# A change to a kernel

A Trainium2 kernel in raw Bass. Each change is traced through the code before it is run; then its result is given, and at the end why.

## The inputs

From the reference program:

~~~python
D_MODEL = 1024
BATCH = 1
SEQ = 1024
DEPTH = 1
N_META = 16
GLA_WIDTH = D_MODEL // 2
GLA_HEADS = 4
GLA_DV = GLA_WIDTH // GLA_HEADS
GLA_DK = GLA_DV // 2
GLA_QK = GLA_HEADS * GLA_DK
GATE_RANK = 16
GATE_NORM = 16.0
CHUNK = 64
SUB = 16
CONV_CH = D_MODEL - GLA_WIDTH
CONV_K = 3
D_FF = 4 * D_MODEL
EPS = 1e-6
PROJ_SIZES = (GLA_QK, GLA_QK, GLA_WIDTH, GLA_WIDTH, GATE_RANK, CONV_CH, CONV_CH, CONV_CH)
PROJ_WIDTH = 2 * GLA_QK + 2 * GLA_WIDTH + GATE_RANK + 3 * CONV_CH
_first_inputs = first_inputs
_narrow_inputs = first_inputs
HEAD_DIM = 64
W_FOX = (D_MODEL * 3 // 8) // HEAD_DIM * HEAD_DIM
N_HEADS_FOX = W_FOX // HEAD_DIM
CONV_CH_2 = D_MODEL // 4
W_DIL = D_MODEL - W_FOX - CONV_CH_2
N_HEADS_DIL = W_DIL // HEAD_DIM
DILATION_PAIRS = ((128, 1), (512, 4), (2048, 16))
CONV_K_2 = 31
FFN_CONV_K = 3
D_FF_2 = ((8 * D_MODEL // 3 + 127) // 128) * 128
Q_BLOCK = 128
OFF_QA = 0
OFF_KA = OFF_QA + W_FOX
OFF_VA = OFF_KA + W_FOX
OFF_FA = OFF_VA + W_FOX
def setup_inputs(seed=0):
    out = dict(first_inputs(seed))
    for name, value in second_inputs(seed + 1).items():
        if name != "x":
            out[name + "_2"] = value
    for name, value in third_inputs(seed + 2).items():
        if name != "x":
            out[name + "_3"] = value
    return out
def setup_inputs(seed=0):
    import zlib
    import numpy as np
    out = dict(_drawn_inputs(seed))
    spreads = {}
    factors = {'norm1_pre_3': 3.638, 'norm1_post_3': 3.91, 'b_pool_3': 3.636}
    for name, (base, spread) in spreads.items():
        noise = np.random.default_rng([zlib.crc32(name.encode()), seed]).standard_normal(out[name].shape)
        drawn = base * np.exp(spread * noise) if base else spread * noise
        out[name] = jnp.asarray(drawn.astype(out[name].dtype))
    for name, factor in factors.items():
        out[name] = (out[name] * factor).astype(out[name].dtype)
    return out
~~~

## The kernel

This version passes the check below. Parts that the changes do not touch are left out, as marked.

~~~python
from contextlib import ExitStack
import numpy as np
import concourse.bass as bass
from concourse import mybir
F = mybir.dt.float32
R = mybir.dt.float32r
BF = mybir.dt.bfloat16
U8 = mybir.dt.uint8
ALU = mybir.AluOpType
ACT = mybir.ActivationFunctionType
AX = mybir.AxisListType
MUL, ADD, SUB, MAX, MIN = ALU.mult, ALU.add, ALU.subtract, ALU.max, ALU.min
P = 128
S = 1024
NMETA = 16
EPS = 1e-6
FF2 = 2816
NPAIR = FF2 // 128
ADAS = [[2 * n, 2 * n + 1] if n < 8 else [n + 8] if n < 24 else [2 * n - 16, 2 * n - 15] if n < 32 else [] for n in range(40)]
assert sum(ADAS, []) == list(range(48))
# ... lines 21 to 27 stand in the diff
ROW_AT = [n for n in range(2, 62) if n < 5 or 14 <= n < 53 and (n - 14) % 12 < 3
          or n >= 18 and (n - 18) % 12 in range(1, 7) or n == 61]
assert len(EARLY) + len(ROW_AT) == 44
LEVELS = (64, 32, 16, 8, 4, 2, 1)
NEG = -1e30
W2 = 6
COLS = {}
def _columns():
    at = 0
    for name, n in (("norm_mix", 8), ("norm_mlp", 8), ("norm_final", 8), ("b_gate", 2), ("gla_norm", 1),
                    ("conv1", 12), ("ln1", 8), ("ln2", 8), ("g_final", 8), ("fox", 3), ("dil", 3),
                    ("conv2", 62), ("conv2_b", 2), ("cn_g", 2), ("cn_b", 2), ("ffn_w", 132), ("ffn_b", 44),
                    ("b_ada", 48), ("n1pre", 8), ("n1post", 8), ("n2pre", 8), ("n2post", 8),
                    ("pscale", 4), ("b_pool", 4), ("b_forget", 1), ("c", 8), ("rcnt", 64)):
        COLS[name] = (at, n)
        at += n
    return at
NCOL = _columns()
class Count:
    def __init__(self, sem, step=1):
        self.sem, self.step, self.n, self.at = sem, step, 0, {}
    def inc(self, *names):
        self.n += self.step
        for name in names:
            assert self.at.get(name, self.n) == self.n, name
            self.at[name] = self.n
        return self.sem, self.step
    def __call__(self, name):
        return self.sem, self.at[name]
    def now(self):
        return self.sem, self.n
class Waits:
    def __init__(self, e):
        self.e, self.passed = e, {}
    def wait_ge(self, sem, value):
        if value > self.passed.get(sem.name, 0):
            self.passed[sem.name] = value
            self.e.wait_ge(sem, value)
class Tally:
    def _none(self, *a, **k):
        return self
    matmul = transpose = activation = tensor_tensor = tensor_scalar = scalar_tensor_tensor = _none
    tensor_copy = memset = reciprocal = tensor_tensor_scan = copy_predicated = tensor_reduce = _none
    tensor_tensor_reduce = bn_stats = bn_aggr = dma_start = wait_ge = then_inc = _none
class Draft(Count):
    def __call__(self, name):
        return self.sem, self.at.get(name, self.step)
def v3(ap, n):
    return ap.rearrange("p (a b) -> p a b", a=n)
def half(hf):
    return slice(512 * hf, 512 * hf + 512)
def blk(c):
    return slice(P * c, P * c + P)
def stream(d):
    wl = [("gr", d["w_gr"], True)]
    def plan(name, ap, split=True):
        wl.append((name, ap, split))
    def mlp(up, dn, name_up, name_dn, sizes, pairs=False, aux=(), aux_at=()):
        first = [sum(sizes[:g]) for g in range(len(sizes))]
        done = [0]
        def extra():
            n, done[0] = done[0], done[0] + 1
            if n in aux_at:
                plan(*aux[aux_at.index(n)], split=False)
        def ups(g):
            for j in range(sizes[g]):
                m = first[g] + j
                if pairs:
                    plan(f"{name_up}a{m}", d[up][m])
                    plan(f"{name_up}b{m}", d[up][NPAIR + m])
                else:
                    plan(f"{name_up}{m}", d[up][m])
                extra()
        ups(0)
        for g in range(len(sizes)):
            if g + 1 < len(sizes):
                ups(g + 1)
            for m in range(8):
                plan(f"{name_dn}{g}_{m}", d[dn][m, :, first[g] * P:(first[g] + sizes[g]) * P])
                extra()
# ... lines 108 to 142 left out
    phases("w_fc1", "w_fc2", "fa1_")
# ... lines 144 to 195 left out
def build(nc, d, out):
    ctx = ExitStack()
    with ctx:
# ... lines 199 to 329 left out
        widx = {name: i for i, (name, ap, sp_) in enumerate(wl)}
# ... lines 331 to 337 left out
        OAT = {"p4": GO, "p7": GO + 16384, "p5": GO + 32768, "p6": GO + 49152}
# ... lines 339 to 344 left out
        def whi_of(name):
            n = int(np.prod(wl[widx[name]][1].shape[1:]))
# ... lines 347 to 353 left out
        def wlo_of(name):
            n = int(np.prod(wl[widx[name]][1].shape[1:]))
            return wlo[widx[name] % 4][:, 0:n]
        def raw_of(name):
            n = int(np.prod(wl[widx[name]][1].shape[1:]))
            return raw[widx[name] % 4][:, 0:n]
        def pair_of(t, n):
            return (f"{t}{2 * n}", f"{t}{2 * n + 1}")
        def part(t, n, p):
            a, b = pair_of(t, n)
            if p in ("p5", "p6", "p3"):
                i = ("p5", "p6", "p3").index(p) + 3 * (n % 2)
                return (HXF[:, i, half(1)], HH[:, i, half(1)]) if i < 4 else (HF[:, i - 4, half(1)], HL[:, i - 4, half(1)])
            name, h = {"p1": (a, 0), "p2": (a, 1), "p7": (b, 0), "p4": (b, 1)}[p]
# ... lines 368 to 376 left out
        WAS = {t: [f"{t}{f}" for f in range(2 * ORD[t]) if f"{t}{f}" in ridx][-2:] for t in DN}
# ... lines 378 to 380 left out
        def hidden(t, n):
            i = (n - ORD[t]) % 2
            return TB[2 * i], TB[2 * i + 1]
        def earlier(t, n, hf):
            m = ORD[t]
# ... lines 386 to 388 left out
        def last_tx(t):
            return dma["h0" if ORD[t] == 2 else "h2"](f"{t}h 28" if ORD[t] == 2 else f"{t}h 30")
# ... lines 391 to 397 left out
        def following(t, n):
            return widx["{}{}_{}".format(DN[t], *divmod(n + 1, 8))]
# ... lines 400 to 469 left out
        def tensor(e):
# ... lines 471 to 496 left out
            def begin(name, hi, lo, toks, nk, k0=0, m=P, ks=None, between=None):
# ... lines 498 to 503 left out
                def step(n):
# ... lines 505 to 525 left out
                    elif n == 3 and name in [pair_of(t, ORD[t] - 1)[1] for t in DN]:
# ... lines 527 to 550 left out
            def fast(t, n):
                bx, bz, by, bw = corners(t, n)
                bank = {"p1": bx, "p2": bx, "p5": bz, "p3": bz, "p6": by, "p7": by, "p4": bw}
                for j, p in enumerate(PARTS):
# ... lines 555 to 557 left out
                    elif p == "p7":
# ... lines 559 to 561 left out
                    elif n > ORD[t]:
                        q.wait_ge(*dv({"p1": f"{t}c11 {n - 1}", "p5": f"{t}c12a {n - 1}", "p6": f"{t}u3 {n - 1}", "p4": f"{t}c21a {n - 1}"}[p]))
                    wh, wl_ = wh_of(t, 7 * (n - ORD[t]) + j), part(t, n, p)[1]
                    for k in range(4):
                        if n == ORD[t] and p in OAT:
                            q.wait_ge(*either(f"{t}o{p[1]}l {k}"))
                        hi, lo = operand(p, k)
                        e.matmul(bank[p], wh[:, blk(k)], hi, start=k == 0 and p not in ("p2", "p7", "p3"), stop=False, skip_group_check=True)
                        e.matmul(bank[p], wh[:, blk(k)], lo, start=False, stop=False, skip_group_check=True)
                        i = e.matmul(bank[p], wl_[:, blk(k)], hi, start=False, stop=k == 3, skip_group_check=True)
                    freed_ = {"p2": pair_of(t, n)[:1], "p7": pair_of(t, n)[1:]}.get(p, ())
                    i.then_inc(*pe.inc(f"{t}{n} {p}", *freed_))
            def fast_all(t):
                take(t + " xz")
                take(t + " yw")
                for n in range(ORD[t], 16):
# ... lines 578 to 1102 left out
            for f in range(4, 2 * ORD["fa1_"]):
                job(f"fa1_{f}", hhs, hls, lambda k: [], 8)
            fast_all("fa1_")
            for n in range(37):
                down("fa1_", n)
# ... lines 1108 to 1115 left out
        def scalar(e):
# ... lines 1117 to 1120 left out
            def highs(upto):
                while todo and widx[todo[0]] <= upto:
                    name = todo.pop(0)
                    q.wait_ge(*dma[f"w{widx[name] % 4}"](name))
                    t = "up" if name[:2] == "dn" else "fa1_"
                    if name == "fa1_1":
                        q.wait_ge(*dv("zu3"))
                    elif name == "fa1_3":
                        q.wait_ge(*pe("sp3"))
                    elif name == "fa2_4_7":
                        q.wait_ge(*pe("fa2_3_7"))
                    elif name in SPLIT:
                        q.wait_ge(*pe(f"{t}14 p6"))
                    elif name in ("dn0_1", "dn0_2", "fa2_0_1", "fa2_0_2"):
                        q.wait_ge(*pe(f"{t}15 p3"))
                    elif name in ("fdn0_6", "fupa6"):
                        q.wait_ge(*pe("fdn0_3" if name == "fdn0_6" else "fdn0_4"))
                    elif ridx[name] >= 2:
                        q.wait_ge(*pe(ring[ridx[name] - 2]))
                    e.activation(whi_of(name), v3(raw_of(name), 2) if name in SPLIT else raw_of(name), ACT.Copy).then_inc(*ac.inc("hi " + name))
            def behind(name):
                highs(widx[name] + 2)
# ... lines 1143 to 1199 left out
            def operands2(t, i):
                for p in ("p6", "p4", "p7"):
                    high(f"{t}o{p[1]}h {i}", OF[p][:, i, :], OH[p][:, i, :], dv(f"{t}o{p[1]}f {i}"))
            def fast_hi(t, w):
                n, p = w // 7 + ORD[t], PARTS[w % 7]
                a, b = pair_of(t, n)
                if p in ("p1", "p2"):
                    q.wait_ge(*dma[f"w{widx[a] % 4}"](a))
                elif p == "p4":
                    q.wait_ge(*dma[f"w{widx[b] % 4}"](b))
                else:
                    q.wait_ge(*dv(f"{t}s{p[1]} {n}"))
                if w > 3:
                    q.wait_ge(*pe(f"{t}{(w - 4) // 7 + ORD[t]} {PARTS[(w - 4) % 7]}"))
                else:
                    q.wait_ge(*pe(WAS[t][w // 2]))
                e.activation(wh_of(t, w), part(t, n, p)[0], ACT.Copy).then_inc(*ac.inc(f"{t}hi {n} {p}"))
# ... lines 1217 to 1231 left out
            def fast_all(t, bias=None):
                for w in range(2 if bias else 0, 4):
                    fast_hi(t, w)
                m = ORD[t]
                for n in range(m, 16):
                    for j in range(7):
                        if 0 < 7 * (n - m) + j < 7 * (16 - m) - 3:
                            fast_hi(t, 7 * (n - m) + j + 3)
# ... lines 1240 to 1245 left out
                        if (n, j) == (15, 1):
                            highs(following(t, -1))
                        elif (n, j) == (15, 4):
                            for k in range(8):
                                q.wait_ge(*pe(f"{t}15 p4" if k < 4 else f"{t}15 p7"))
                                high_down(t, k, k, 0)
                highs(following(t, 0))
                fast_square(t, 15, 1, bias)
                fast_square(t, 15, 0, bias)
            def down(t, n):
                if n < 39:
                    highs(following(t, n))
                elif t == "up":
                    highs(widx["gg0"])
# ... lines 1260 to 1263 left out
            highs(0)
# ... lines 1265 to 1267 left out
            highs(1)
# ... lines 1269 to 1381 left out
            highs(widx["up2"])
# ... lines 1383 to 1385 left out
            highs(widx["up3"])
            fast_all("up")
            def after_row(name):
                i = widx[name] + 1
                if i < len(wl) and not wl[i][2]:
                    highs(i + 2)
# ... lines 1392 to 1649 left out
                    behind(f"zu{m}")
                if m == 0:
                    yb(3)
                gelu(f"zu{m}", UU[:, m, :], pbias[:, m:m + 1])
            for k in (1, 2):
                high(f"y3h{k}", UU[:, k, :], HH[:, k, :], dv(f"uu{k}"))
            behind("zu3")
            high("y3h3", UU[:, 3, :], HH[:, 3, :], dv("uu3"))
            def mixed(m, hf=None):
                h = slice(0, S) if hf is None else half(hf)
                tag = "" if hf is None else f" h{hf}"
                o_ = ps[slot[f"wo3{m}"]][:, h]
                q.wait_ge(*pe(f"wo3{m} h0" if hf == 0 else f"wo3{m}"))
                if m > 2 and hf != 1:
                    q.wait_ge(*dv(f"nm acc{m - 2}" if m < 7 else "nm acc5"))
                t = T[(m - 1) % 2] if m else T[2]
                e.activation(t[:, h], o_, ACT.Square).then_inc(*ac.inc(f"nm sq{m}{tag}"))
                e.activation(MIX[:, m, h], o_, ACT.Copy, scale=gains[:, 8 + m:9 + m]).then_inc(*ac.inc(f"mix{m}{tag}", *([] if hf == 0 else [f"free wo3{m}"])))
            def root_half(n, hf, at_):
                q.wait_ge(*pe(f"{n} ss{hf}"))
                e.activation(rms[:, 4 * hf:4 * hf + 4], misc[:, at_:at_ + 4], ACT.Sqrt, scale=1.0 / 1024, bias=epsc[:]).then_inc(*ac.inc(f"{n} sd h{hf}"))
            for m in range(6):
                behind(f"wo3{m}")
                if m == 0:
                    q.wait_ge(*dv("y3l2"))
                    q.wait_ge(*po("y3l3"))
                    q.wait_ge(*dv("uu3"))
                mixed(m)
            mixed(6, 0)
            mixed(7, 0)
            root_half("nm", 0, 512)
            mixed(6, 1)
            behind("wo36")
            highs(widx["fa1_1"])
            done = 0
            for hf in range(2):
                h = half(hf)
                for k in range(8):
                    high(f"hh6 {k} {hf}", X[:, k, h], HH[:, k, h], either(f"x6 {k} {hf}"), pe("wo37"), scale=gains[:, 16 + k:17 + k])
                    if (k, hf) == (1, 0):
                        mixed(7, 1)
                        highs(widx["fa1_2"])
                    elif (k, hf) == (5, 0):
                        root_half("nm", 1, 512)
                    elif (k, hf) == (7, 0):
                        highs(widx["fa1_3"])
                    elif (k, hf) == (7, 1):
                        root_half("nx", 0, 0)
                    t = T[(k - 1) % 2] if k else T[2]
                    if k == 0:
                        q.wait_ge(*pe(f"nm ss{hf}"))
                    elif k > 2:
                        q.wait_ge(*either(f"nx acc{k - 2} h{hf}"))
                    else:
                        q.wait_ge(*dv(f"nm acc7 h{hf}"))
                    e.activation(t[:, h], X[:, k, h], ACT.Square).then_inc(*ac.inc(f"nx sq{k} h{hf}"))
            q.wait_ge(*pe("fa1_0"))
            q.wait_ge(*dv("nx acc7 h1"))
            e.activation(T[0][:], ps[slot["fa1_0"]][:], ACT.Copy).then_inc(*ac.inc("fa1_c0", "free fa1_0"))
            root_half("nx", 1, 512)
            for i in range(4):
                high(f"fa1_o5f {i}", OF["p5"][:, i, :], OF["p5"][:, i, :], dv(f"fa1_o5d {i}"), scale=gains[:, 16 + i:17 + i])
            for hf in range(2):
                q.wait_ge(*pe(f"nx sp{hf}"))
                if hf == 0:
                    q.wait_ge(*pe("fa1_1"))
                e.activation(RT[:, half(hf)], misc[:, half(hf)], ACT.Copy).then_inc(*ac.inc("nx rt" if hf else "nx rt0"))
            def on_last7(m):
                square("nf", m, X[:, m, :], dv(f"fa2_ x4 {m}"), *([spilled("fa1_", f) for f in (28, 29, 30, 31)] if m == 0 else []))
                e.activation(X[:, m, :], X[:, m, :], ACT.Copy, scale=gains[:, 24 + m:25 + m]).then_inc(*ac.inc(f"xg {m}"))
            def relu(f):
                q.wait_ge(*dv(f"fa1_t{f}"))
                e.activation(T[f % 3][:], T[f % 3][:], ACT.Relu, bias=bias7(f)).then_inc(*ac.inc(f"fa1_r{f}"))
            def bias7(f):
                return pbias[:, 12 + f:13 + f]
            def fa1_square(f):
                q.wait_ge(*ac(f"fa1_r{f}"))
                e.activation(T[f % 3][:], T[f % 3][:], ACT.Square).then_inc(*ac.inc(f"fa1_s{f}"))
            for f in range(3):
                relu(f)
# ... lines 1730 to 1751 stand in the diff
                down("fa1_", n)
                if g == 0:
                    q.wait_ge(*pe(f"fa2_0_{j}"))
                    q.wait_ge(*dma[f"x{j}"]("spill2"))
                    q.wait_ge(*dv("nx acc7 h1"))
                    e.activation(X[:, j, :], ps[slot[f"fa2_0_{j}"]][:], ACT.Copy).then_inc(*ac.inc(f"fa2_ x0 {j}", f"free fa2_0_{j}"))
                elif g == 4 and 0 < j < 6:
                    on_last7(j - 1)
            for hf in range(2):
                h = half(hf)
                for m in (5, 6, 7):
                    q.wait_ge(*dv(f"fa2_ x4 {m} h{hf}"))
                    q.wait_ge(*dv(f"nf acc{m - 2}" if m < 7 else f"nf acc5 h{hf}"))
                    e.activation(T[(m - 1) % 2][:, h], X[:, m, h], ACT.Square).then_inc(*ac.inc(f"nf sq{m} h{hf}"))
                    e.activation(X[:, m, h], X[:, m, h], ACT.Copy, scale=gains[:, 24 + m:25 + m]).then_inc(*ac.inc(f"xg {m} h{hf}"))
                root_half("nf", hf, 512)
        def vector(e):
            q = Waits(e)
            def tt(o, a, b, op, *names):
                e.tensor_tensor(o, a, b, op).then_inc(*dv.inc(*names))
            def stt(o, a, s_, b, op0, op1, *names):
                e.scalar_tensor_tensor(out=o, in0=a, scalar=s_, in1=b, op0=op0, op1=op1).then_inc(*dv.inc(*names))
            def copy(o, a, *names):
                e.tensor_copy(o, a).then_inc(*dv.inc(*names))
            def by_rt(g, dst, *names):
                q.wait_ge(*pe(g))
                e.tensor_tensor(dst, ps[slot[g]][:], RT[:], MUL).then_inc(*dv.inc("free " + g, *names))
            def low(n, x, g, hi, dst):
                q.wait_ge(*ac(n.replace("hl", "hh")))
                e.scalar_tensor_tensor(out=dst, in0=x, scalar=g, in1=hi.bitcast(F), op0=MUL, op1=SUB).then_inc(*dv.inc(n))
            def square_sum(n, k):
                if k == 0:
                    return
                q.wait_ge(*ac(f"{n} sq{k}"))
                if k > 1:
                    q.wait_ge(*either(f"{n} acc{k - 1}"))
                e.tensor_tensor(T[2][:], T[2][:], T[(k - 1) % 2][:], ADD).then_inc(*dv.inc(f"{n} acc{k}"))
            def square_sums(n, k, g2):
                q.wait_ge(*ac(f"{n} sq{k}"))
                if k == 0:
                    e.tensor_scalar(T[1][:], T[2][:], g2, None, MUL).then_inc(*dv.inc(f"{n} accb0"))
                else:
                    x = ps[slot[n + " sq"]][:]
                    q.wait_ge(*dv(f"{n} accb{k - 1}"))
                    tt(T[2][:], x, T[2][:], ADD, f"{n} acc{k}")
                    stt(T[1][:], x, g2, T[1][:], MUL, ADD, f"{n} accb{k}", *((f"free {n} sq",) if k == 7 else ()))
            def factors(n, double=False):
                s1, r1, s2_, r2, r12 = (rms[:, 8 * i:8 * i + 8] for i in range(5))
                q.wait_ge(*ac(n + " sd"))
                e.reciprocal(r1, s1).then_inc(*dv.inc(n + " r1"))
                q.wait_ge(*dv.now())
                if double:
                    tt(s2_, r1, r1, MUL, n + " r1r1")
                    q.wait_ge(*pe(n + " ssb"))
                    q.wait_ge(*dv.now())
                    tt(s2_, s2_, misc[:, 520:528], MUL, n + " s2")
                    q.wait_ge(*ac(n + " sd2"))
                    e.reciprocal(r2, s2_).then_inc(*dv.inc(n + " r2"))
                    q.wait_ge(*dv.now())
                    tt(r12, r1, r2, MUL, n + " r12")
            def log_min(n, zs, bias, o_min, *names):
                q.wait_ge(*ac(n + " abs"))
                e.tensor_scalar(o_min, zs, bias, 0.0, ADD, MIN).then_inc(*dv.inc(*names))
            def log_sum(n, o_min, o_abs):
                q.wait_ge(*ac(n + " ln"))
                q.wait_ge(*dv.now())
                tt(o_abs, o_min, o_abs, SUB, n + " log")
            e.memset(ones[:], 1.0).then_inc(*dv.inc("ones"))
            e.memset(epsc[:], EPS).then_inc(*dv.inc("epsc"))
            e.memset(onec[:], 1.0).then_inc(*dv.inc("onec"))
            q.wait_ge(*dma["const"]("ident"))
            copy(identb[:], ident[:], "consts")
            q.wait_ge(*dv.now())
            tt(gprod[:, 0:8], col("norm_final", 0, 8), col("ln1", 0, 8), MUL, "gprod")
            tt(gsq[:, 0:8], col("norm_final", 0, 8), col("norm_final", 0, 8), MUL, "gsq3")
            tt(gsq[:, 8:16], col("g_final", 0, 8), col("g_final", 0, 8), MUL, "gsq5")
            q.wait_ge(*dma["meta"]("meta"))
            for k in range(8):
                i = e.tensor_scalar(TM[:, k, :], XM[:, k, :], col("norm_mix", k), None, MUL)
            i.then_inc(*dv.inc("tm"))
# ... lines 1832 to 1984 left out
            def operands2(t, i, g):
                x = X[:, i + 4, :]
                q.wait_ge(*ac(f"{t}o5f {i}"))
                stt(OF["p6"][:, i, :], x[:, half(1)], g(i + 4), OF["p5"][:, i, :], MUL, SUB, f"{t}o6f {i}")
                q.wait_ge(*dv.now())
                stt(OF["p4"][:, i, :], x[:, half(0)], g(i + 4), OF["p6"][:, i, :], MUL, SUB, f"{t}o4f {i}")
                stt(OF["p7"][:, i, :], X[:, i, half(0)], g(i), OF["p6"][:, i, :], MUL, SUB, f"{t}o7f {i}")
            def operand_lows(t, i):
                for p, tok in (("p5", f"{t}o6f {i}"), ("p6", f"{t}o7f {i}"), ("p4", f"{t}o4f {i}"), ("p7", f"{t}o7f {i}")):
# ... lines 1994 to 1996 left out
            def drain(t, f, bias):
                x = T[f % 3]
                q.wait_ge(*pe(f"{t}{f}"))
                if f > 2:
                    q.wait_ge(*spilled(t, f - 3))
                if bias and f == 0:
                    q.wait_ge(*ac("fa1_c0"))
                    tt(x[:], x[:], RT[:], MUL, "fa1_t0")
                elif bias:
                    tt(x[:], ps[slot[f"{t}{f}"]][:], RT[:], MUL, f"{t}t{f}", f"free {t}{f}")
                else:
                    stt(x[:], ps[slot[f"{t}{f}"]][:], 0.0, RT[:], MAX, MUL, f"{t}t{f}", f"free {t}{f}")
                    q.wait_ge(*dv.now())
                    tt(x[:], x[:], x[:], MUL, f"{t}s{f}")
            def fast_sums(t, n):
                a, b = pair_of(t, n)
                q.wait_ge(*dma[f"w{widx[a] % 4}"](a))
                q.wait_ge(*dma[f"w{widx[b] % 4}"](b))
                q.wait_ge(*pe(f"{t}{n - 2} p3" if n > ORD[t] + 1 else pair_of(t, ORD[t] - 1)[1] + " half"))
                a1, a2, b1, b2 = raw_of(a)[:, half(0)], raw_of(a)[:, half(1)], raw_of(b)[:, half(0)], raw_of(b)[:, half(1)]
                s1, s2, s3 = (part(t, n, p)[0] for p in ("p5", "p6", "p3"))
                tt(s1, b1, b2, ADD, f"{t}s5 {n}")
                tt(b1, b1, a1, SUB, f"{t}s7 {n}")
                q.wait_ge(*dv(f"{t}s5 {n}"))
                tt(s2, s1, a1, SUB, f"{t}s6 {n}")
                q.wait_ge(*dv.now())
                tt(s3, a2, s2, SUB, f"{t}s3 {n}")
# ... lines 2024 to 2028 left out
            def fast_step(t, n, p, bias):
# ... lines 2030 to 2032 left out
                if p == "p6":
                    q.wait_ge(*ac(f"{t}s {n}"))
                    if n > ORD[t]:
                        q.wait_ge(*spilled(t, earlier(t, n, 0)))
                    tt(ha[:, 1, :], hb[:, 1, :], by, ADD, f"{t}u2 {n}")
                elif p == "p7":
# ... lines 2039 to 2045 left out
                elif p == "p4":
# ... lines 2047 to 2056 left out
            def fast_all(t, bias=False):
                for n in range(ORD[t], 16):
                    if n < 15:
                        fast_sums(t, n + 1)
                    fast_step(t, n, "p6", bias)
                    fast_step(t, n, "p7", bias)
# ... lines 2063 to 2069 left out
                    fast_step(t, n, "p4", bias)
# ... lines 2071 to 2114 left out
            for f in range(4):
                if f == 3:
                    fast_sums("up", 2)
                drain("up", f, False)
# ... lines 2119 to 2464 left out
                        tt(HL[:, k, :], UU[:, k, :], HH[:, k, :].bitcast(F), SUB, f"y3l{k}")
                q.wait_ge(*ac(f"zu{m}"))
                q.wait_ge(*dv.now())
                tt(UU[:, m, :], UU[:, m, :], t[:], MUL, f"uu{m}")
            for m in range(4):
                if m == 3:
                    for k in range(4, 8):
                        q.wait_ge(*ac(f"y3h{k}"))
                        tt(HL[:, k, :], YB[:, k - 4, :], HH[:, k, :].bitcast(F), SUB, f"y3l{k}")
                by_rt(f"zu{m}", UU[:, m, :], f"zu{m}")
                if m == 1:
                    spatial(0)
                if m:
                    spatial(m)
            def add_half(n, k, hf):
                h = half(hf)
                q.wait_ge(*ac(f"{n} sq{k} h{hf}"))
                if k > 1:
                    q.wait_ge(*(dv(f"{n} acc{k - 1}") if (n, k) in (("nm", 6), ("nf", 5)) else either(f"{n} acc{k - 1} h{hf}")))
                tt(T[2][:, h], T[2][:, h], T[(k - 1) % 2][:, h], ADD, f"{n} acc{k} h{hf}")
            def factors_half(n, hf):
                q.wait_ge(*ac(f"{n} sd h{hf}"))
                e.reciprocal(rms[:, 8 + 4 * hf:12 + 4 * hf], rms[:, 4 * hf:4 * hf + 4]).then_inc(*dv.inc(f"{n} r1 h{hf}"))
            for m in range(6):
                square_sum("nm", m)
                if m == 0:
                    q.wait_ge(*pe("n5 one"))
                    for k in range(8):
                        q.wait_ge(*ac("n5 sq7"))
                        stt(X[:, k, :], X[:, k, :], col("g_final", k), ps[slot["n5 one"]][:], MUL, MUL, f"x5n {k}", *(("free n5 one",) if k == 7 else ()))
            add_half("nm", 6, 0)
            add_half("nm", 7, 0)
            factors_half("nm", 0)
            add_half("nm", 6, 1)
            for hf in range(2):
                h = half(hf)
                q.wait_ge(*pe(f"nm sp{hf}"))
                for n in range(11):
                    if n < 8:
                        q.wait_ge(*ac(f"mix{n}" if n < 6 else f"mix{n} h{hf}"))
                        tt(MIX[:, n, h], MIX[:, n, h], misc[:, h], MUL, f"mixn {n} {hf}")
                        if n % 2 == 0:
                            q.wait_ge(*dv.now())
                            tt(X[:, n, h], X[:, n, h], MIX[:, n, h], ADD, f"x6 {n} {hf}")
                    if 2 <= n < 10:
                        k = n - 2
                        q.wait_ge(*ac(f"hh6 {k} {hf}"))
                        stt(HL[:, k, h], X[:, k, h], gains[:, 16 + k:17 + k], HH[:, k, h].bitcast(F), MUL, SUB, f"hl6 {k} {hf}")
                    if 4 <= n:
                        add_half("nx", n - 3, hf)
                    if (n, hf) == (3, 0):
                        add_half("nm", 7, 1)
                    elif (n, hf) == (7, 0):
                        factors_half("nm", 1)
            factors_half("nx", 0)
            def fc_gain(k):
                return gains[:, 16 + k:17 + k]
            for k in range(8):
                q.wait_ge(*at_x6(k))
            q.wait_ge(*pe("wo37"))
            operands1("fa1_")
            factors_half("nx", 1)
            def on_last7(m):
                square_sum("nf", m)
            def first_copy_x(j):
                return ac(f"fa2_ x0 {j}")
            def fresh(p, i):
                if p == "p6":
                    q.wait_ge(*ac(f"fa1_o5f {i}"))
                    stt(OF["p6"][:, i, :], X[:, i + 4, half(1)], fc_gain(i + 4), OF["p5"][:, i, :], MUL, SUB, f"fa1_o6f {i}")
                    return
                q.wait_ge(*dv(f"fa1_o6f {i}"))
                x, g = (X[:, i + 4, half(0)], fc_gain(i + 4)) if p == "p4" else (X[:, i, half(0)], fc_gain(i))
                stt(OF[p][:, i, :], x, g, OF["p6"][:, i, :], MUL, SUB, f"fa1_o{p[1]}f {i}")
            def fresh_low(p, i):
                q.wait_ge(*dv({"p5": f"fa1_o6f {i}", "p6": f"fa1_o7f {i}", "p4": f"fa1_o4f {i}", "p7": f"fa1_o7f {i}"}[p]))
                q.wait_ge(*ac(f"fa1_o{p[1]}h {i}"))
                tt(OL[p][:, i, :], OF[p][:, i, :], OH[p][:, i, :].bitcast(F), SUB, f"fa1_o{p[1]}l {i}")
            for i in range(4):
                fresh("p6", i)
# ... lines 2545 to 2563 stand in the diff
            for n in range(8, 40):
                g, j = divmod(n, 8)
                q.wait_ge(*(dv(f"fa2_ x{g - 1} {j}") if g > 1 else first_copy_x(j)))
                if n < 37:
                    to_x(f"fa2_{g}_{j}", j, f"fa2_ x{g} {j}")
                if g == 4 and 0 < j < 6:
                    on_last7(j - 1)
            def last_x(m, hf):
                h = half(hf)
                name = f"fa2_4_{m}"
                q.wait_ge(*pe(name if hf else name + " h0"))
                q.wait_ge(*dv(f"fa2_ x3 {m}"))
                tt(X[:, m, h], ps[slot[name]][:, h], X[:, m, h], ADD, f"fa2_ x4 {m} h{hf}")
            def outputs(hf, *ks):
                h = half(hf)
                q.wait_ge(*pe(f"nf sp{hf}"))
                for k in ks:
                    q.wait_ge(*ac(f"xg {k}" if k < 5 else f"xg {k} h{hf}"))
                    if k in (2, 5, 7):
                        y_ = ps[slot[f"fa2_4_{(5, 6, 7)[(2, 5, 7).index(k)]}"]][:, h]
                        tt(y_, X[:, k, h], misc[:, h], MUL, f"xo {k} {hf}")
                        q.wait_ge(*dma[f"xr{k}"](f"xr{k}"))
                        q.wait_ge(*dv.now())
                        tt(XR[:, k, h], y_, XR[:, k, h], ADD, f"out {k} {hf}")
                    else:
                        tt(X[:, k, h], X[:, k, h], misc[:, h], MUL, f"xo {k} {hf}")
            last_x(5, 0)
            last_x(6, 0)
            add_half("nf", 5, 0)
            last_x(7, 0)
            add_half("nf", 6, 0)
            add_half("nf", 7, 0)
            last_x(5, 1)
            factors_half("nf", 0)
            add_half("nf", 5, 1)
            outputs(0, 0, 1)
            last_x(6, 1)
            outputs(0, 2, 3, 4)
            last_x(7, 1)
            outputs(0, 5, 6)
            factors_half("nf", 1)
            outputs(0, 7)
            outputs(1, *range(8))
        def gpsimd(e):
            q = Waits(e)
            q.wait_ge(*dma["const"]("ident"))
            q.wait_ge(*dv("consts"))
            todo = list(cut)
            def lows(upto):
                while todo and widx[todo[0]] <= upto:
                    name = todo.pop(0)
                    q.wait_ge(*ac("hi " + name))
                    if name in SPLIT:
                        e.tensor_tensor(v3(wlo_of(name), 2), v3(raw_of(name), 2), whi_of(name).bitcast(F), SUB).then_inc(*po.inc("lo " + name))
                        continue
                    e.tensor_tensor(wlo_of(name), raw_of(name), whi_of(name).bitcast(F), SUB).then_inc(*po.inc("lo " + name))
            def behind(name):
                lows(widx[name] + 2)
            def tt(o, a, b, op, *names):
                e.tensor_tensor(o, a, b, op).then_inc(*po.inc(*names))
            def square_sum(n, k):
                q.wait_ge(*ac(f"{n} sq{k}"))
                if k > 1:
                    q.wait_ge(*either(f"{n} acc{k - 1}"))
                tt(T[2][:], T[2][:], T[(k - 1) % 2][:], ADD, f"{n} acc{k}")
            def low(n, x, hi, dst, tok):
                q.wait_ge(*tok)
                tt(dst, x, hi.bitcast(F), SUB, n)
            lows(0)
            q.wait_ge(*ac("hmh"))
            tt(HM[:, :, 1, :], TM[:], HM[:, :, 0, :].bitcast(F), SUB, "hml")
            lows(1)
            for k in (2, 4, 6):
                square_sum("n1", k)
            for name in ("gr", "k0", "k1"):
                behind(name)
            q.wait_ge(*pe("zm"))
            e.memset(T[2][:], 1.0).then_inc(*po.inc("ones"))
            q.wait_ge(*po.now())
            e.memset(v3(T[2][:], 8)[:, :, 0:1], 0.0).then_inc(*po.inc("keep"))
# ... lines 2644 to 2663 left out
            def row_tile(name, vec, *tok):
                w_ = raw_of(name).rearrange("p (k m) -> p k m", k=8)
                q.wait_ge(*dma[f"w{widx[name] % 4}"](name))
# ... lines 2667 to 2669 left out
            def fast_lo(t, w):
                n, p = w // 7 + ORD[t], PARTS[w % 7]
                x, o = part(t, n, p)
                q.wait_ge(*ac(f"{t}hi {n} {p}"))
                if p in ("p1", "p4", "p5"):
                    q.wait_ge(*dv(f"{t}s6 {n}"))
                elif p in ("p2", "p6"):
                    q.wait_ge(*dv(f"{t}s3 {n}"))
                e.tensor_tensor(o, x, wh_of(t, w).bitcast(F), SUB).then_inc(*po.inc(f"{t}lo {n} {p}"))
            def fast_all(t):
                m = 7 * (16 - ORD[t])
# ... lines 2681 to 2686 left out
            def down(t, n):
                if n < 39:
                    lows(following(t, n))
                elif t == "up":
                    lows(widx["gg0"])
# ... lines 2692 to 2695 left out
            lows(widx["up1"])
            lows(widx["up3"])
# ... lines 2698 to 2759 left out
            def row2_step(n, name):
                if n in ROW_AT:
                    f = row_of(n)
                    row_tile(f"b{f}", mod[:, 0:8] if f < 12 else mod[:, 24:32], dv("mod"))
                    lows(widx[name] + 3)
# ... lines 2765 to 2795 left out
            for n in (1, 3, 5, 7):
                q.wait_ge(*dv(f"mixn {n} 0"))
                tt(X[:, n, half(0)], X[:, n, half(0)], MIX[:, n, half(0)], ADD, f"x6 {n} 0")
                if n == 1:
                    lows(widx["fa1_2"])
                elif n == 7:
                    lows(widx["fa1_3"])
# ... lines 2803 to 2805 left out
            lows(widx[pair_of("fa1_", ORD["fa1_"] - 1)[1]])
            fast_all("fa1_")
            for n in range(40):
                down("fa1_", n)
# ... lines 2810 to 2815 left out
        def sync(e):
# ... lines 2817 to 2831 left out
            def behind(name):
                loads(widx[name] + 4)
# ... lines 2834 to 2902 left out
            def fast_all(t):
                m = 2 * ORD[t]
# ... lines 2905 to 2909 left out
                for n in range(ORD[t], 16):
                    loads(widx[f"{t}0"] + 2 * n + 4)
                    loads(widx[f"{t}0"] + 2 * n + 5)
# ... lines 2913 to 2917 left out
                    if n == 14:
                        for k in range(4, 8):
                            reload(t, k, k, 0, pe(f"{t}15 p6"))
# ... lines 2921 to 3008 left out
            fast_all("fa1_")
            for n in range(40):
                down("fa1_", n)
# ... lines 3012 to 3132 left out
def plan_block3(plan, plan_mlp, d):
# ... lines 3134 to 3138 left out
    plan_mlp("w_fc1", "w_fc2", "fa1_", "fa2_", 8, 8)
# ... lines 3140 to 3151 left out
~~~

## The check

Each version is built for the chip and then run in the instruction-level simulator with its race detector on. The run must end, and the outputs must be finite and agree with the reference within bounds. A version can fail by a data race, a semaphore race, a deadlock, NaN or inf, wrong values, a read of memory that it has not written, or a refusal by the build. The simulator fills memory that was never written with NaN and refuses most reads of bytes that still belong to an earlier tile. The race detector takes semaphore waits and drains, with what follows from them, as order. Queue order serves between TensorE's matmuls and transposes, except in the row-tile case below; on another engine it does not order a compute instruction's write after an earlier compute instruction's read, whatever the distance. It also counts as data races, when nothing orders them, two engines on one PSUM bank and 32-partition quadrant, reads included; two matmuls from different row tiles of one tiling mode into one bank and quadrant; and two Pool instructions in which different Q7 cores both read or both write the same 16 partitions, the cores being counted from each operand's start partition. A wait on an engine's compute instruction covers its earlier compute instructions. Most reads of SBUF or PSUM bytes last written under another tensor's name are refused, padding included.

## Change 1, to the kernel above

~~~diff
--- before.py
+++ after.py
@@ -21,7 +21,7 @@
 PARTS = ("p1", "p5", "p6", "p4", "p7", "p2", "p3")
 DN = {"up": "dn", "fa1_": "fa2_"}
 SIZES, FIRST = [8, 4, 4, 8, 8], [0, 8, 12, 16, 24]
-ORD = {"up": 2, "fa1_": 3}
+ORD = {"up": 2, "fa1_": 2}
 FAST = {f"{t}{f}" for t in DN for f in range(2 * ORD[t], 32)}
 SPLIT = ("dn0_0", "fa2_0_0")
 EARLY = ("qa1", "qa2", "ka0", "ka1")
@@ -1730,22 +1730,16 @@
                 fa1_square(f)
                 high(f"fa1_o5h {f}", OF["p5"][:, f, :], OH["p5"][:, f, :])
             high("fa1_o5h 3", OF["p5"][:, 3, :], OH["p5"][:, 3, :])
-            highs(widx["fa1_4"])
+            for w in range(2):
+                fast_hi("fa1_", w)
             for i in range(4):
                 high(f"fa1_o6h {i}", OF["p6"][:, i, :], OH["p6"][:, i, :], dv(f"fa1_o6f {i}"))
             relu(3)
             fa1_square(3)
-            highs(widx["fa1_5"])
             for i in range(4):
                 high(f"fa1_o4h {i}", OF["p4"][:, i, :], OH["p4"][:, i, :], dv(f"fa1_o4f {i}"))
-            relu(4)
-            fa1_square(4)
-            for w in range(2):
-                fast_hi("fa1_", w)
             for i in range(4):
                 high(f"fa1_o7h {i}", OF["p7"][:, i, :], OH["p7"][:, i, :], dv(f"fa1_o7f {i}"))
-            relu(5)
-            fa1_square(5)
             fast_all("fa1_", bias7)
             for n in range(40):
                 g, j = divmod(n, 8)
@@ -2545,19 +2539,17 @@
             q.wait_ge(*ac("nx rt"))
             for f in range(3):
                 drain("fa1_", f, True)
+            fast_sums("fa1_", 2)
             for i in range(4):
                 fresh_low("p5", i)
             for i in range(4):
-                fresh("p4", i)
+                fresh("p7", i)
+                fresh_low("p6", i)
             drain("fa1_", 3, True)
             for i in range(4):
-                fresh("p7", i)
-                fresh_low("p6", i)
-            drain("fa1_", 4, True)
+                fresh("p4", i)
             for i in range(4):
                 fresh_low("p4", i)
-            fast_sums("fa1_", 3)
-            drain("fa1_", 5, True)
             for i in range(4):
                 fresh_low("p7", i)
             fast_all("fa1_", True)
~~~

### Trace

1. The diff, hunk by hunk.
- Constants: `ORD["fa1_"]` goes from 3 to 2, which moves `FAST`, `WAS`, `pair_of(t, ORD[t]-1)`, `hidden` and the fast loops to n = 2..15.
- Scalar: `highs` for fa1_4 and fa1_5 go, as do `relu`/`fa1_square` 4 and 5. `fast_hi` 0 and 1 move ahead of the o6h highs.
- Vector: drains 4 and 5 go, and `fast_sums("fa1_", 2)` follows drain 2. `fresh("p7")` with `fresh_low("p6")` now precedes drain 3, and `fresh("p4")` follows it. Buffers include OF, OH, OL, T, raw, HXF, HH and HL; the semaphore vector posts on is dv.

2. Does the fast path accept n = 2? `part` with n % 2 = 0 gives i = 0, 1, 2, so half 1 of HXF/HH rows 0..2. n = 3 gives i = 3, 4, 5, so HH row 3 and HL rows 0, 1. `fast_sums("fa1_", 2)` tests `n > ORD[t] + 1`, 2 > 3, false, so it waits for `fa1_3 half`. n = 3 takes the same wait, and n = 4 waits for `fa1_2 p3`. "up" already has ORD 2 with this numbering. The exact meaning of "half" sits in omitted lines.

3. Do the scalar and vector queues cross? Scalar's `fast_hi` w = 1 is p5 at n = 2 and waits for `fa1_s5 2`. Vector posts that after drains 0..2, which need T0..T2 and `fa1_3 half`, but no later scalar item on the printed lines. Vector's p5 lows need o5h, which scalar issues before `fast_hi`. p6 lows need o6h, which follows it. relu(3) waits for t3, which needs no o4h. o4h waits for o4f, issued after drain 3. No cycle appears here.

4. Are the deleted relus matched? Vector drops drains 4 and 5, scalar drops relu and square 4 and 5, and `range(4, 2 * ORD["fa1_"])` in tensor becomes empty. These agree.

5. The reordered operands: who reads OF["p6"]? `fresh("p4", i)` and `fresh("p7", i)` both take `OF["p6"][:, i, :]` as in1. Old order: p4 for i = 0..3, then p7 i followed by p6 low i. New order: p7 i, p6 low i, for i = 0..3, then drain 3, then p4 for i = 0..3. So p4 reads after the p6 low has been written.

6. Does `OL["p6"]` share bytes with `OF["p6"]`? The view definitions are left out. OAT places p4, p7, p5, p6 at GO, +16384, +32768, +49152, a pitch of 16384 bytes. One operand is 4 × 512 × 4 = 8192 bytes, so the pitch holds two arrays, while OF, OH and OL would need 24576. OH must be apart from OF, because the low is OF minus OH.

7. The waits point the same way. `fresh_low` waits for p5 on `o6f`, the reader of OF p5, and for p6 on `o7f`, formerly its last reader. p4 and p7, which no other operand reads, wait on their own tokens. Since the low already waits for the scalar's high of that operand, the reader waits serve only if the low overwrites OF. In-place it is, by this inference.

8. Trips in the new order. i = 0: o7f 0 reads OF p6 row 0, then `fa1_o6l 0` overwrites it with a residual. i = 1: the low waits for `o7f 1`, which covers o6l 0. i = 3: the low waits for `o7f 3`, covering o6l 0..2, and then writes row 3. Next comes drain 3: it waits for pe `fa1_3` and the spill of f = 0, and its product reads PSUM and RT. `fresh("p4", i)` waits only for `dv("fa1_o6f i")`, long passed, so `Waits` emits nothing.

9. Does anything order `o6l 3` before p4's read of row 3? Between them are drain 3 and p4 rows 0..2, none waiting for a dv value as high as o6l 3. The pe and DMA tokens depend on fa1_3's matmuls and T0's spill, not on that low. The Trainium skill says of VectorE that its DRAIN does not make a same-engine read after write safe. This is an unordered write and read of the same SBUF bytes.

10. Rows 0..2 are ordered, but p4 subtracts a residual in place of x·g − o5. That is a finite wrong p4 operand, feeding every p4 product and so the final values.

11. Weighing. Row 3's unordered pair is present on every schedule and is reported while running, ahead of the output comparison; the wrong p4 values come second. If the views carry separate names, a refused read is possible. The remaining doubt is the aliasing, inferred from pitch and waits. The forecast is a data race on OF/OL p6.

Verdict before the run: it fails with a data race (chance of passing: 12 in 100).

### Result

The version read memory that it had not written, or went out of bounds.

~~~text
RuntimeError: Attempt to read data for sbuf tensor OFp6_180 (id: 137) accessed memory that's potentially conflicting with
  - OLp6_176 (line 209, 
~~~

## Trying a fix

Step 5 found the order and step 7 the overlay: the refused read of OFp6_180 (id 137) is the p4 operand's, after the p6 low wrote OLp6_176. The repair must put each row's p4 read before that low, whose wait for `fa1_o7f {i}` then covers both readers.

~~~diff
--- before.py
+++ after.py
@@ -2544,9 +2544,8 @@
                 fresh_low("p5", i)
             for i in range(4):
+                fresh("p4", i)
                 fresh("p7", i)
                 fresh_low("p6", i)
             drain("fa1_", 3, True)
-            for i in range(4):
-                fresh("p4", i)
             for i in range(4):
                 fresh_low("p4", i)
~~~

Row i of the p6 operand is now read for p4 and p7 before its low is written, and the wait for `fa1_o7f {i}` covers the earlier `fa1_o4f {i}`. No count changes and scalar gets its p4 token sooner. The risk is a fault the refused read hid: ring slots, spills or banks of the fast path starting at n = 2, in left-out lines. "up" already runs there, which makes a pass somewhat more likely than not. Chance of passing: 66 in 100.

The patched version passed the check.

The run confirms that the order p4, p7, p6 low removes the refused read, and that it hid no second fault in the check; the patched version was not run on a chip. It cures the fault and adds no wait. It gives up one part of the change, p4's place after drain 3. Keeping that place would have meant moving `fresh_low("p6", i)` behind the p4 loop and making it wait for `fa1_o4f {i}`, since its wait for `fa1_o7f {i}` would no longer cover the p4 read of the bytes it overwrites.

## Why change 1 failed

The deciding rule is the check's own: most reads of SBUF or PSUM bytes last written under another tensor's name are refused, and this one was. Before the change the p4 loop ran ahead of the loop with the p6 lows, so each row's low followed both readers.

A chip would be harmed too (not run): p4's operand would subtract the residual o6 − hi(o6) in place of o6, finite and wrong. That follows from the code, not from a skill page.

The trace in hindsight. Steps 5 to 8 reached the cause. Step 11 went wrong. It ranked a race on row 3 first, "present on every schedule and is reported while running", and put the refused read behind "If the views carry separate names". The code reaches the shared bytes through `OF[p]` and `OL[p]`, so the printed lines made two tensor names probable, though only the message settles it; that condition deserved more weight than the race. Program order also decides it: p4 at i = 0 reads row 0 before row 3 is reached, so a refusal there comes before the row 3 pair.

Step 10's wrong values are real but never reach a comparison. Step 9's missing wait on row 3 is not shown to be a fault by any run; the patched version lacks that order of accesses altogether.

To carry over. When loops over operands that share bytes under two names are reordered, list every reader of the old name other than the writing instruction itself and check that each precedes the write under the new one and that a wait or an explicit drain orders the write after it. If a reader comes after that write and is ordered after it, and the bytes are not written again under the old name in between, expect the refused read at the first such row, before any race on a later row or any value comparison.
